# A change to a kernel

A Trainium2 kernel in raw Bass. Each change is traced through the code before it is run; then its result is given, and at the end why.

## The inputs

From the reference program:

~~~python
D_MODEL = 1024
BATCH = 1
SEQ = 256
DEPTH = 1
CHUNK = 64
N_META = 16
BLOCK = math.gcd(N_META, CHUNK)
N_MIXERS = 2
N_LAYERS_A = (DEPTH + N_MIXERS - 1) // N_MIXERS
N_LAYERS_B = DEPTH // N_MIXERS
EPS = 1e-6
D_FF = 2816
A_HEADS = 8
A_DK = D_MODEL // 2 // A_HEADS
A_DV = D_MODEL // A_HEADS
A_CONV = 4
A_QK = A_HEADS * A_DK
A_V = A_HEADS * A_DV
A_COLS = 2 * A_QK + 2 * A_V + 2 * A_HEADS
B_HEADS = 8
B_DK = 128
B_DV = D_MODEL // B_HEADS
B_F = B_HEADS * B_DK
B_I = B_HEADS * B_DV
B_COLS = 2 * B_F + 2 * B_I
DEPTH_2 = 2
HEAD_DIM = 64
N_ATT_HEADS = 8
ATT_WIDTH = N_ATT_HEADS * HEAD_DIM
N_CONV_GROUPS = 8
CONV_WIDTH = 512
MIX_WIDTH = ATT_WIDTH + CONV_WIDTH
IN_COLS = 4 * ATT_WIDTH + 4 * CONV_WIDTH
CONV_K = 3
DILATED_CONFIGS = ((128, 1), (512, 4), (2048, 16))
NUM_BUCKETS = 32
MAX_DISTANCE = 1024
Q_BLOCK = 128
_drawn_inputs = setup_inputs
def setup_inputs(seed=0):
    out = dict(first_inputs(seed))
    for name, value in second_inputs(seed + 1).items():
        if name != "x":
            out[name + "_2"] = value
    return out
def setup_inputs(seed=0):
    import zlib
    import numpy as np
    out = dict(_drawn_inputs(seed))
    spreads = {}
    factors = {'a_conv_b': 3.932, 'rel_bias_2': 3.425, 'post_norm_g_2': 4.11}
    for name, (base, spread) in spreads.items():
        noise = np.random.default_rng([zlib.crc32(name.encode()), seed]).standard_normal(out[name].shape)
        drawn = base * np.exp(spread * noise) if base else spread * noise
        out[name] = __import__('jax').numpy.asarray(drawn.astype(out[name].dtype))
    for name, factor in factors.items():
        out[name] = (out[name] * factor).astype(out[name].dtype)
    return out
~~~

## The kernel

This version passes the check below. Parts that the changes do not touch are left out, as marked.

~~~python
from contextlib import ExitStack
from functools import partial
import numpy as np
import concourse.bass as bass
from concourse import mybir
F32 = mybir.dt.float32
F32R = mybir.dt.float32r
ALU = mybir.AluOpType
ACT = mybir.ActivationFunctionType
AX_X = mybir.AxisListType.X
P = 128
D = 1024
KT = D // P
S = 256
NMETA = 16
T = S + NMETA
DFF = 2816
NF = DFF // P
NH = 8
EPS = 1e-6
NEG = -1.0e30
CH = 1024
NB_FFN = 2 * NF + NF
NB_A = 25 + 8
NB_L = 40
NCHUNK = 2 * NB_FFN + NB_A + 2 * NB_L
NADA = 48
V_NG = 0
V_CW = V_NG + 48
V_CB = V_CW + 32
V_BADA = V_CB + 8
V_PRE = V_BADA + 48
V_POST = V_PRE + 16
V_CW2 = V_POST + 16
V_C = V_CW2 + 24
V_GB = V_C + 8
NVEC = V_GB + 2
C_ID = 0
C_ONE = C_ID + 128
C_MASK = C_ONE + 128
C_E3 = C_MASK + 272
C_FOLD = C_E3 + 8
NCONST = C_FOLD + 128
def bucket_of(rel):
    n = np.abs(rel)
    nf = np.maximum(n, 1).astype(np.float32)
    large = 8 + (np.log(nf / np.float32(8)) / np.float32(np.log(1024 / 8)) * np.float32(8)).astype(np.int32)
    large = np.minimum(large, 15)
    return np.where(rel > 0, 16, 0) + np.where(n < 8, n, large)
def shape_constants():
# ... lines 51 to 57 left out
    c[:, C_FOLD:C_FOLD + 128] = np.tile(np.eye(32), (4, 4))
# ... lines 59 to 62 left out
    mult = (np.abs(rel) <= 64).astype(np.float64) + (rel % 4 == 0) + (rel % 16 == 0)
# ... lines 64 to 66 left out
class Eng:
    def __init__(self, sem):
        self.sem, self.n, self.ops, self.seen = sem, 0, [], {}
    def wait(self, *marks):
        for m in marks:
            if m is not None and self.seen.get(id(m[0]), 0) < m[1]:
                self.seen[id(m[0])] = m[1]
                self.ops.append((None, m))
    def __call__(self, fn, *after):
        self.wait(*after)
        self.n += 1
        self.ops.append((fn, (self.sem, 1)))
        return (self.sem, self.n)
    def quiet(self, fn, *after):
        self.wait(*after)
        self.ops.append((fn, None))
    def dma(self, fn, mark, *after):
        self.wait(*after)
        self.ops.append((fn, (mark[0], 16)))
        return mark
    def replay(self, eng):
        for fn, m in self.ops:
            if fn is None:
                eng.wait_ge(m[0], m[1])
            elif m is None:
                fn()
            else:
                fn().then_inc(m[0], m[1])
def build(nc, xT, wst, wada, vec, cst, tab, rb, outT):
    ctx = ExitStack()
    with ctx:
        def sb(name, shape, dt=F32, c=ctx):
            return c.enter_context(nc.sbuf_tensor(name, shape, dt))
        def sem(name):
            return ctx.enter_context(nc.semaphore(name))
        NRAW, NW, NADR = 5, 5, 3
        raw = sb("raw", [P, NRAW, CH])
        w1 = sb("w1", [P, NW, CH], F32R)
        w2 = sb("w2", [P, NW, CH], F32R)
        hT = sb("hT", [P, KT, T])
        u1 = sb("u1", [P, KT, T], F32R)
        u2 = sb("u2", [P, KT, T], F32R)
        yg = sb("yg", [P, KT, T])
        sq = sb("sq", [P, 4, T])
        sqa = sb("sqa", [P, 3, T])
        sqg = sb("sqg", [P, 2, T])
        hyg = sb("hyg", [P, 2, T])
        wts = sb("wts", [P, 24])
        dz = sb("dz", [P, 256], F32R)
        sums = sb("sums", [P, 12])
# ... lines 117 to 123 left out
        mod = sb("mod", [P, 48])
        part = sb("part", [P, 96])
        G2 = sb("G2", [P, 2, KT])
        GP2 = sb("GP2", [P, 2, KT])
        sst = sb("sst", [P, 4])
        rst = sb("rst", [P, 4])
        eps3 = sb("eps3", [P, 4])
        eps0 = sb("eps0", [P, 4])
        Bt = sb("Bt", [P, NH, 384])
        ps = ctx.enter_context(nc.psum_tensor("ps", [P, 8, 512], F32))
        se = {k: sem("s_" + k) for k in ("pe", "act", "dve", "pool")}
        pe, act, dve, pool = (Eng(se[k]) for k in ("pe", "act", "dve", "pool"))
        sp = Eng(None)
# ... lines 137 to 140 left out
        s_out, s_msk, s_fold = sem("s_out"), sem("s_msk"), sem("s_fold")
        ident = cs[:, C_ID:C_ID + 128]
        ones = cs[:, C_ONE:C_ONE + 128]
        drt = nc.dram_tensor("bias_rows", [NH, 512], F32)
        m_x = []
        def load_x(q):
            m_x.extend(2 * [sp.dma(partial(nc.sync.dma_start, hT[:, 2 * q:2 * q + 2, :], xT[:, 2 * q:2 * q + 2, :]),
                                   (s_x[q], 16))])
# ... lines 149 to 151 left out
        def load():
            c = st["load"]
            st["load"] += 1
            m = (s_raw[c % NRAW], 16 * (c // NRAW + 1))
            landed[c] = sp.dma(partial(nc.sync.dma_start, raw[:, c % NRAW, :], wst[c]), m, freed.get(c - NRAW))
        def advance(upto):
            while st["split"] <= min(upto, NCHUNK - 1):
                c = st["split"]
                st["split"] += 1
                while st["load"] < min(c + NRAW, NCHUNK):
                    load()
                r, a, b = raw[:, c % NRAW, :], w1[:, c % NW, :], w2[:, c % NW, :]
                m = upper[c] = act(partial(nc.scalar.copy, a, r), landed[c], used.get(c - NW))
                split[c] = freed[c] = dve(partial(nc.vector.tensor_tensor, b, r, a.bitcast(F32), ALU.subtract),
                                          m, landed[c], used.get(c - NW))
        def chunk(ahead=NW - 1):
            c = st["use"]
            st["use"] += 1
            if ahead:
                advance(c + ahead)
            pe.wait(split[c])
            return c
        def done_chunk(c, mark):
            used[c] = mark
        free = {b: None for b in range(8)}
        rot = [0]
        def take():
            b = rot[0] % 4
            rot[0] += 1
            return b
        def tile_products(out, c, kt, x1, x2, first, last, mark):
            o = (kt % 8) * P
            a, b = w1[:, c % NW, o:o + P], w2[:, c % NW, o:o + P]
            pe.quiet(partial(nc.tensor.matmul, out, a, x1, start=first, stop=False))
            pe.quiet(partial(nc.tensor.matmul, out, a, x2, start=False, stop=False))
            f = partial(nc.tensor.matmul, out, b, x1, start=False, stop=last)
            return pe(f) if mark else pe.quiet(f)
        HB = 3
        ready = []
        def head(x1, x2, n, high, low, order=range(KT), hook=None, nb=HB):
            c_ = [chunk(0 if i else NW - 1) for i in range(nb)]
            b_ = [take() for _ in range(nb)]
# ... lines 194 to 214 left out
            for b, c in zip(b_, c_):
                m = tile_products(ps[:, b, 0:n], c, kt, x1[:, kt, :], x2[:, kt, :], False, True, True)
                done_chunk(c, m)
                ready.append((b, m))
        def block(x1, x2, n, mid=None, at=KT - 2, ahead=NW - 1):
            if ready:
                return ready.pop(0)
# ... lines 222 to 230 left out
            return b, m
        def row_of_tiles(n_out, n_k, x1, x2, n, evac, after, paired=True):
            t = 0
            c = None
            if n_k == KT:
                head(x1, x2, n, *after)
                for j in range(n_out):
                    evac(j, *block(x1, x2, n, partial(early_sums, n, paired) if late or j == n_out - 1 else None))
                return
            for j in range(n_out):
                b = take()
                pe.wait(free[b])
                for kt in range(n_k):
                    if j == n_out - 1 and n == T and kt in (8, 12, 16):
                        first_boundary_sums(kt // 4 - 2)
                    elif j == n_out - 1 and n == S and kt == n_k // 2:
                        early_sums(n, paired)
                    pe.wait(after[kt] if j == 0 else None)
                    if t % 8 == 0:
                        c = chunk()
                    end = t % 8 == 7 or kt == n_k - 1
                    m = tile_products(ps[:, b, 0:n], c, t, x1[:, kt, :], x2[:, kt, :], kt == 0, kt == n_k - 1, end)
                    if t % 8 == 7:
                        done_chunk(c, m)
                    t += 1
                evac(j, b, m)
# ... lines 257 to 259 left out
        def ada_load():
            k = ad["load"]
            ad["load"] += 1
            adr = sb_adr[k // 24]
            ada_land[k] = sp.dma(partial(nc.sync.dma_start, adr[:, k % NADR, :], wada[k]),
                                 (s_ada[k % NADR], 16 * (k // NADR + 1)), ada_used.get(k - NADR))
# ... lines 266 to 278 left out
        def ada_fold(third, acc, tr):
            a = slice(1024 * third, 1024 * third + 1024)
            m = dve(partial(nc.vector.transpose, tr[:, a], acc[:, a]), acc_m[third])
            part_m[third] = dve(partial(nc.vector.tensor_reduce, part[:, 32 * third:32 * third + 32],
                                        tr[:, a].rearrange("p (c f) -> p c f", f=32), AX_X, ALU.add),
                                m, part_m.get("used"))
        def ada_sums(l):
            pe.wait(free[4], m_fold, *[part_m[t] for t in range(3)])
            m = pe(partial(nc.tensor.matmul, ps[:, 4, 256:352], cs[:, C_FOLD:C_FOLD + 128], part[:, :], start=True,
                           stop=True))
            part_m["used"] = m
            for a in range(4):
                p = slice(32 * a, 32 * a + 32)
                mm = dve(partial(nc.vector.tensor_tensor, mod[p, 24 * l:24 * l + 24], ps[p, 4, 256 + a:352:4],
                                 vc[p, V_BADA + 24 * l:V_BADA + 24 * l + 24], ALU.add), m, m_vec)
            free[4] = mod_m[l] = mm
        def warm(count):
            pe.wait(free[4], m_cst)
            for _ in range(count):
                pe.quiet(partial(nc.tensor.matmul, ps[:, 4, 0:128], ones, ones, start=True, stop=True))
        def dense(count):
            pe.wait(free[4], m_dz)
            for _ in range(count):
                pe.quiet(partial(nc.tensor.matmul, ps[:, 4, 0:256], dz[:, 0:128], dz[:, :], start=True, stop=True))
        mod_m, part_m = {}, {}
        sqr, sgr, hyr = [None] * 4, [None] * 2, [None] * 2
        state = {"sqi": 0}
        def tok_tiles(n):
            return [(0, 128), (128, 256)] + ([(256, 272)] if n == T else [])
        def sum_tiles(n):
            return [(16, 144), (144, 272), (0, 16)] if n == T else [(0, 128), (128, 256)]
        SUM_Y, SUM_G, SUM_C = (0, 2, 4), (1, 3, 5), (0, 1, 2)
        def column_sums(bank, src, n, w, cols, first, last, *after):
            pe.wait(*after, free[bank] if first else None)
            tt = sum_tiles(n)
            nw = w[1] - w[0]
            for j, (a, e) in enumerate(tt):
                f = partial(nc.tensor.matmul, ps[0:e - a, bank, cols[j]:cols[j] + nw], src[:, a:e],
                            wts[:, w[0]:w[1]], start=(first and j == 0), stop=last, skip_group_check=True)
                m = pe(f) if j == len(tt) - 1 else pe.quiet(f)
            return m
        W_ONE, W_TWO = (0, 1), (1, 2)
        late = []
        def evac_tile(src, n, off, k, gain, gw, after, paired):
            i, i2 = state["sqi"] % 4, state["sqi"] % 2
            state["sqi"] += 1
# ... lines 325 to 337 left out
                def row_sums():
                    sqr[i] = state["sum"] = column_sums(7, sq[:, i, :], n, w, SUM_Y, k == 0, last, q)
# ... lines 340 to 362 left out
            else:
# ... lines 364 to 371 left out
                c = dve(partial(nc.vector.scalar_tensor_tensor, hyg[:, i2, 0:n], src, gain, h, ALU.mult,
                                ALU.mult), q, hyr[i2])
                hyr[i2] = state["sum_c"] = column_sums(5, hyg[:, i2, :], n, W_TWO, SUM_C, False, True, c)
            return act(to_yg, after, c)
        def early_sums(n, paired):
            while late:
                late.pop(0)()
            if "ya" in state:
                column_sums(7, sqa[:, 0, :], n, W_ONE, SUM_Y, True, False, state.pop("ya"))
                state["early"] = (pe.sem, pe.n)
                if paired:
                    state["early"] = column_sums(7, sqa[:, 1, :], n, W_ONE, SUM_G, False, False, state["ga"])
        def first_boundary_sums(part):
            if part == 0:
                state["early"] = column_sums(7, sqa[:, 0, :], T, W_ONE, SUM_Y, True, False, state.pop("ya"))
            elif part == 1:
                state["early"] = column_sums(7, sqa[:, 1, :], T, W_ONE, SUM_G, False, False, state["ga"])
            else:
                state["early"] = column_sums(5, sqa[:, 2, :], T, W_TWO, SUM_C, True, False, state["ca"])
        def spread(bank, n, col, m):
            for j, (a, e) in enumerate(sum_tiles(n)):
                mm = pe(partial(nc.tensor.transpose, ps[:, bank, a:e], col[0:e - a, j:j + 1].broadcast_to([e - a, P]),
                                cs[0:e - a, C_ID:C_ID + e - a]), m, free[bank])
            return mm
        def rms_broadcast(n):
            tt = sum_tiles(n)
            nt = len(tt)
            m = dve(partial(nc.vector.tensor_scalar, sst[:, 0:2], ps[:, 7, 0:4:2], EPS, None, ALU.add),
                    state["sum"], state.get("pow"))
            if nt == 3:
                m = dve(partial(nc.vector.tensor_scalar, sst[0:16, 2:3], ps[0:16, 7, 4:5], EPS, None, ALU.add))
            free[7] = m
            m = state["pow"] = pool(partial(nc.gpsimd.tensor_tensor, rst[:, 0:nt], sst[:, 0:nt], eps3[:, 0:nt],
                                            ALU.pow), m, m_eps, state.get("bc"))
            warm(3)
            state["bc"] = spread(6, n, rst, m)
            return state["bc"]
        def rms_pair(n, eps_of=None):
            nt = len(sum_tiles(n))
            if eps_of is None:
                m = dve(partial(nc.vector.tensor_scalar, sst[:, 0:2], ps[:, 7, 0:4:2], EPS, None, ALU.add),
                        state["sum"], state.get("pow"))
            else:
                m = dve(partial(nc.vector.tensor_tensor, sst[:, 0:2], ps[:, 7, 0:4:2], eps_of[:, 0:2], ALU.add),
                        state["sum"], state.get("pow"))
                m = dve(partial(nc.vector.tensor_tensor, sst[0:16, 2:3], ps[0:16, 7, 4:5], eps_of[0:16, 2:3],
                                ALU.add))
            m1 = state["pow"] = pool(partial(nc.gpsimd.tensor_tensor, rst[:, 0:nt], sst[:, 0:nt], eps3[:, 0:nt],
                                             ALU.pow), m, m_eps, state.get("bc"))
            mc = dve(partial(nc.vector.tensor_copy, sums[:, 0:4], ps[:, 7, 0:4]))
            if nt == 3:
                mc = dve(partial(nc.vector.tensor_copy, sums[0:16, 4:6], ps[0:16, 7, 4:6]))
            free[7] = mc
            mc = dve(partial(nc.vector.tensor_copy, sums[:, 6:8], ps[:, 5, 0:2]), state["sum_c"])
            if nt == 3:
                mc = dve(partial(nc.vector.tensor_copy, sums[0:16, 8:9], ps[0:16, 5, 2:3]))
            free[5] = mc
            if n == T:
                bias_rows(0)
                dense(1)
            else:
                dense(4)
            r1 = spread(6, n, rst, m1)
            rows = [P, P, 16]
            dve.wait(mc, m1)
            for j in range(nt):
                p = rows[j]
                g, c = SUM_G[j], 6 + SUM_C[j]
                mt = dve(partial(nc.vector.scalar_tensor_tensor, sst[0:p, j:j + 1], sums[0:p, g:g + 1],
                                 rst[0:p, j:j + 1], sums[0:p, c:c + 1], ALU.mult, ALU.add))
            dve.wait(mt)
            for j in range(nt):
                p = rows[j]
                mt = dve(partial(nc.vector.scalar_tensor_tensor, msh[0:p, j:j + 1], sst[0:p, j:j + 1],
                                 rst[0:p, j:j + 1], msh[0:p, j:j + 1], ALU.mult, ALU.add), state.get("pow2"))
            mt = dve(partial(nc.vector.tensor_scalar, msh[:, 0:nt], msh[:, 0:nt], EPS, None, ALU.max), mt)
            m2 = state["pow2"] = pool(partial(nc.gpsimd.tensor_tensor, rst2[:, 0:nt], msh[:, 0:nt], eps3[:, 0:nt],
                                              ALU.pow), mt, state.get("bc2"))
            if n == T:
                bias_rows(1)
                dense(3)
            else:
                dense(6)
            r2 = spread(5, n, rst2, m2)
            state["bc"], state["bc2"] = r1, r2
            return r1, r2
        tmpr = [None] * 4
        ustate = {"use": None}
        um, um1 = {}, {}
        def normalise(n, off, gain, shift, r_mark, h_marks, extra=None, step=None, bank=6):
            out = []
            for k in range(KT):
# ... lines 464 to 466 left out
                m = dve(partial(nc.vector.scalar_tensor_tensor,
                    tmp[:, i, 0:n], hT[:, k, off:off + n], gain(k), ps[:, bank, 0:n], ALU.mult, ALU.mult),
                    r_mark, h_marks[k], tmpr[i], extra)
                last = m
                if shift is None:
                    a = act(partial(nc.scalar.copy, u1[:, k, 0:n], tmp[:, i, 0:n]), m, ustate["use"])
                    out.append((k, i, a, None))
                else:
                    a = act(partial(nc.scalar.activation, u1[:, k, 0:n], tmp[:, i, 0:n], ACT.Identity,
                                                                  bias=shift(k)), m, ustate["use"])
                    out.append((k, i, a, shift(k)))
                um1[k] = a
                if k >= 1:
                    low(out, n)
            free[bank] = last
            low(out, n)
            return None
        def add_and_normalise(n, off, ygm, hm, gain, shift, extra=None, eps_of=None):
            r1, r2 = rms_pair(n, eps_of)
            mul, res = {}, {}
            def scaled(k):
                if k < KT:
                    mul[k] = dve(partial(nc.vector.tensor_tensor, yg[:, k, 0:n], yg[:, k, 0:n], ps[:, 6, 0:n],
                                         ALU.mult), r1, ygm[k])
                    if k == KT - 1:
                        free[6] = mul[k]
            def added(k):
                if k < KT:
                    eng, e = (dve, nc.vector) if k in (0, 4) else (pool, nc.gpsimd)
                    res[k] = eng(partial(e.tensor_tensor, hT[:, k, off:off + n], hT[:, k, off:off + n],
                                         yg[:, k, 0:n], ALU.add), mul[k], hm[k])
            def step(k):
                if k == 0:
                    scaled(0)
                    added(0)
                scaled(k + 1)
                added(k + 1)
            normalise(n, off, gain, shift, r2, res, extra, step, 5)
            return [res[k] for k in range(KT)]
        def low(out, n):
            k, i, a, s = out.pop(0)
            if s is None:
                m = dve(partial(nc.vector.tensor_tensor, u2[:, k, 0:n], tmp[:, i, 0:n],
                                                        u1[:, k, 0:n].bitcast(F32), ALU.subtract), a)
            else:
                m = dve(partial(nc.vector.scalar_tensor_tensor, u2[:, k, 0:n], tmp[:, i, 0:n], s,
                                                               u1[:, k, 0:n].bitcast(F32), ALU.add,
                                                               ALU.subtract), a)
            tmpr[i] = m
            um[k] = m
        first, r0 = {}, tmp[:, 2, :]
        def first_input(k):
            g = vc[:, V_NG + k:V_NG + k + 1]
            um1[k] = act(partial(nc.scalar.mul, u1[:, k, :], hT[:, k, :], g), m_x[k], m_vec)
            um[k] = dve(partial(nc.vector.scalar_tensor_tensor, u2[:, k, :], hT[:, k, :], g,
                                u1[:, k, :].bitcast(F32), ALU.mult, ALU.subtract), um1[k], m_x[k], m_vec)
# ... lines 523 to 536 left out
                first["sq"] = sqr[p] = dve(partial(nc.vector.tensor_tensor, sq[:, i, :], sq[:, p, :], sq[:, i, :],
                                                   ALU.add), q, first["sq"])
        def first_sums():
            i = (KT - 1) % 4
            state["early"] = column_sums(7, sqa[:, 0, :], T, W_ONE, SUM_Y, True, False, first["acc"], m_wts)
            m = sqr[i] = column_sums(7, sq[:, i, :], T, W_ONE, SUM_Y, False, True, first["sq"])
            m = dve(partial(nc.vector.tensor_scalar, sst[:, 0:2], ps[:, 7, 0:4:2], EPS, None, ALU.add), m)
            m = dve(partial(nc.vector.tensor_scalar, sst[0:16, 2:3], ps[0:16, 7, 4:5], EPS, None, ALU.add))
            free[7] = m
            dve.wait(m)
            dve(partial(nc.vector.tensor_copy, msh[:, 0:3], sst[:, 0:3]))
            dve(partial(nc.vector.tensor_scalar, eps0[:, 0:3], sst[:, 0:3], EPS, None, ALU.mult))
            first["pow"] = state["pow"] = pool(partial(nc.gpsimd.tensor_tensor, rst[:, 0:3], sst[:, 0:3],
                                                       eps3[:, 0:3], ALU.pow), m, m_eps)
        def first_spread():
            m = state["bc"] = spread(6, T, rst, first["pow"])
            first["r"] = free[6] = dve(partial(nc.vector.tensor_copy, r0, ps[:, 6, 0:T]), m)
# ... lines 554 to 559 left out
        m_cst = sp.dma(partial(nc.sync.dma_start, cs[:, 0:C_MASK], cst[:, 0:C_MASK]), (s_in[0], 16))
        m_eps = pool(partial(nc.gpsimd.memset, eps3[:, :], -0.5))
# ... lines 562 to 576 left out
        W_MIX = 6
        def gain_weight(c, g, n=1):
            dve(partial(nc.vector.scalar_tensor_tensor, wts[:, c + 1:c + 2 * n:2], g, 1.0 / D, g, ALU.mult, ALU.mult),
                (dve.sem, dve.n))
            return (c, c + 2)
# ... lines 582 to 599 left out
        m_rb = sp.dma(partial(nc.sync.dma_start, rbs[32:40, :], cst[32:40, C_ID + 32:C_ID + 40]), (s_in[4], 32))
        def bias_rows(half):
            if half == 0:
                br_m["bank"] = take()
            b, a = br_m["bank"], slice(256 * half, 256 * half + 256)
            pe.wait(m_tb, m_rb, free[b])
            m = pe(partial(nc.tensor.matmul, ps[0:8, b, a], rbs[:, :], tb[:, a], start=True, stop=True,
                           skip_group_check=True))
            if half == 1:
                m = free[b] = act(partial(nc.scalar.copy, brow, ps[0:8, b, :]), m)
                dst = bass.AP(tensor=drt, offset=0, ap=[[512, NH], [1, 512]])
                br_m["d"] = sp.dma(partial(nc.sync.dma_start, dst, brow), (s_in[5], 16), m)
        def bias_tile(h, w):
            src = bass.AP(tensor=drt, offset=512 * h, ap=[[1, P], [1, 384]])
            return sp.dma(partial(nc.sync.dma_start, Bt[:, h, :], src), (s_in[5], 32 + 16 * h), w)
        br_m = {}
        def first_blocks(x1, x2):
            out = []
            def f(w, c, kt, x, **kw):
                return partial(nc.tensor.matmul, ps[:, b, 0:T], w[:, c % NW, kt * P:kt * P + P], x[:, kt, :], **kw)
            for c in range(2):
# ... lines 621 to 641 left out
                out.append((b, m))
            def sums():
                pe.wait(m_cst)
                first_sums()
            out.append(block(x1, x2, T, sums, ahead=2))
            out.append(block(x1, x2, T, first_spread, KT - 4, 3))
            return out
        def ffn(n, gh_of, guard, hm, off, gw):
            fx = ExitStack()
            h1 = sb(f"h1_{n}", [P, NF, n], F32R, fx)
# ... lines 652 to 664 left out
            dve.wait(guard)
            sp.wait(guard)
            for _ in range(NADR):
                ada_load()
            def finish():
                j, m = pend.pop(0)
                i = j % 2
                a = act(partial(nc.scalar.copy, h1[:, j, :], hf[:, i, :]), m)
                hmk[j] = hfr[i] = dve(partial(nc.vector.tensor_tensor, h2[:, j, :], hf[:, i, :],
                                                                 h1[:, j, :].bitcast(F32), ALU.subtract), a)
# ... lines 675 to 679 left out
            for j in range(NF):
# ... lines 681 to 688 left out
                if n == T:
                    z = free[bg] = dve(partial(nc.vector.tensor_tensor, zg[:, i, :], ps[:, bg, 0:n], r0, ALU.mult),
                                       mg, first["r"], sir[i])
                    s = sir[i] = act(partial(nc.scalar.activation, si[:, i, :], zg[:, i, :], ACT.Silu), z, hfr[i])
                m = free[bu] = dve(partial(nc.vector.tensor_tensor, hf[:, i, :], si[:, i, :], ps[:, bu, 0:n],
                                                                   ALU.mult), s, mu, hfr[i])
                pend.append((j, m))
                if len(pend) > 1:
                    finish()
            ustate["use"] = mu
            finish()
            act.wait(m_gh)
            def evac(j, b, mk):
                while j < 4 and 0 < ad["use"] % 24 < ((17, 20, 22, 24) if n == T else (22, 23, 24, 24))[j]:
                    ada_step(acc)
                if 3 <= j < 6:
                    ada_fold(j - 3, acc, sb_adr[-1].rearrange("p a c -> p (a c)"))
                if j == 6:
                    ada_sums(0 if n == T else 1)
                free[b] = ygm[j] = evac_tile(ps[:, b, 0:n], n, off, j, gh_of(j), gw, mk, True)
            ygm = {}
            row_of_tiles(KT, NF, h1, h2, n, evac, hmk)
            return ygm
        def add_back(n, off, ygm, hm):
            r = rms_broadcast(n)
            res, mul = {}, {}
            def add(k):
                eng, e = (pool, nc.gpsimd) if k in (1, 3, 5) else (dve, nc.vector)
                res[k] = eng(partial(e.tensor_tensor, hT[:, k, off:off + n], hT[:, k, off:off + n],
                                     yg[:, k, 0:n], ALU.add), mul[k], hm[k])
            for k in range(KT):
                mul[k] = dve(partial(nc.vector.tensor_tensor, yg[:, k, 0:n], yg[:, k, 0:n], ps[:, 6, 0:n],
                                     ALU.mult), r, ygm[k])
                if k:
                    add(k - 1)
            free[6] = mul[KT - 1]
            add(KT - 1)
            return [res[k] for k in range(KT)]
        def vg(i):
            return lambda k: vc[:, V_NG + 8 * i + k:V_NG + 8 * i + k + 1]
        hm = m_x
        ygm = ffn(T, lambda j: gh[:, j:j + 1], None, hm, 0, w_ffn[0])
        hm = add_and_normalise(T, 0, ygm, hm, vg(2), None, eps_of=eps0)
        m_G = {}
        ax = ExitStack()
        zp = sb("zp", [P, 2, T + 3], F32, ax)
        cv = sb("cv", [P, 2, T], F32, ax)
# ... lines 736 to 738 left out
        SW = sb("SW", [P, 4, 640], F32, ax)
# ... lines 740 to 758 left out
        act.wait((dve.sem, dve.n))
        pool.wait(pe_done, (act.sem, act.n), (dve.sem, dve.n))
        pool(partial(nc.gpsimd.memset, Vs[:, 2, :, :], 0.0))
        pool(partial(nc.gpsimd.memset, SW[:, :, 256:368], 0.0))
# ... lines 763 to 836 left out
        def gate_block(h):
            b, m = block(x1[:, :, 16:T], x2[:, :, 16:T], S)
            ogm[h] = free[b] = act(partial(nc.scalar.activation, og[:, h, :], ps[:, b, 0:S], ACT.Tanh, scale=0.5), m)
# ... lines 840 to 852 left out
        COL = [(0, 0, 0, 256, 128), (368, 368, 112, 256, 128), (256, 624, 240, 256, 16)]
# ... lines 854 to 916 left out
        def low_y():
            h, a = pend_y.pop(0)
            yw[h] = dve(partial(nc.vector.tensor_tensor, y2[:, h, :], og[:, h, :], y1[:, h, :].bitcast(F32),
                                ALU.subtract), a)
# ... lines 921 to 934 left out
        ygm = {}
        def last_outputs(i):
            if i in (1, 3):
                output((6, 7)[i // 2])
            elif i == 4:
                low_y()
        def evac_mix(gain, ygm, paired=True):
            def evac(j, b, mk_):
                free[b] = ygm[j] = evac_tile(ps[:, b, 0:S], S, 16, j, gain(j), None, mk_, paired)
            return evac
        row_of_tiles(KT, KT, y1, y2, S, evac_mix(vg(3), ygm), (yw1, yw, range(KT), last_outputs))
        hm = add_and_normalise(S, 16, ygm, hm, vg(4), None)
        guard = (pe.sem, pe.n)
        ygm = ffn(S, lambda j: gh[:, 8 + j:9 + j], guard, hm, 16, w_ffn[1])
        def layer_gains(l):
            dve.wait(mod_m[l])
            m_G = dve(partial(nc.vector.scalar_tensor_tensor,
                G2[:, l, :], mod[:, 24 * l + 8:24 * l + 16], 1.0, vc[:, V_PRE + 8 * l:V_PRE + 8 * l + 8],
                ALU.add, ALU.mult))
            m_G = dve(partial(nc.vector.tensor_tensor,
                GP2[:, l, :], mod[:, 24 * l + 16:24 * l + 24], vc[:, V_POST + 8 * l:V_POST + 8 * l + 8], ALU.mult))
            if l == 0:
                gain_weight(W_MIX, GP2[:, l, :], KT)
            return m_G
        def layer(l, ygm, hm):
            hm = add_and_normalise(S, 16, ygm, hm, lambda k: G2[:, l, k:k + 1],
                                   lambda k: mod[:, 24 * l + k:24 * l + k + 1], m_G[l])
            if l == 0:
                m_G[1] = layer_gains(1)
            ygm = {}
            lx = ExitStack()
            qk = sb(f"qk{l}", [P, 8, S], F32, lx)
            Vt = sb(f"Vt{l}", [P, 2, 512], F32, lx)
            sg = sb(f"sg{l}", [P, 4, S], F32, lx)
            Sb = sb(f"Sb{l}", [P, 4, 2, S], F32, lx)
            PT = sb(f"PT{l}", [P, 2, 2, S], F32, lx)
# ... lines 971 to 973 left out
            cw_ = sb(f"cw{l}", [P, 5, S], F32, lx)
            m1 = sb(f"m1{l}", [P, 8, S], F32R, lx)
            m2 = sb(f"m2{l}", [P, 8, S], F32R, lx)
            lx.close()
            pool.wait((pe.sem, pe.n))
            g = (pe.sem, pe.n)
            act.wait(g)
# ... lines 981 to 1008 left out
            def silu2(dst, b, m, w, wr=None):
                a = act(partial(nc.scalar.activation, w, ps[:, b, 0:S], ACT.Tanh, scale=0.5), m, wr)
                q = free[b] = dve(partial(nc.vector.scalar_tensor_tensor, dst, w, 1.0, ps[:, b, 0:S], ALU.add,
                                                                         ALU.mult), a)
                return q
# ... lines 1014 to 1034 left out
            def weights2(k):
                for h in (2 * k, 2 * k + 1):
                    i = h % 4
                    r_ = dve(partial(nc.vector.reciprocal, st_[:, i, 4:6], st_[:, i, 2:4]), ex[h])
                    for t in range(2):
                        nrm[h] = pool(partial(nc.gpsimd.tensor_scalar, Sb[:, i, t, :], Sb[:, i, t, :],
                                              st_[:, i, 4 + t:5 + t], None, ALU.mult), r_)
            def transposes(h):
                i = h % 4
                pe.wait(free[5], nrm[h])
                for j in range(2):
                    for t in range(2):
                        mt = pe(partial(nc.tensor.transpose,
                            ps[:, 5, S * j + 128 * t:S * j + 128 * t + 128], Sb[:, i, t, 128 * j:128 * j + 128],
                            ident))
                sbr[i] = mt
                ptm[h] = free[5] = act(partial(nc.scalar.copy, PT[:, h % 2, :, :],
                                                          ps[:, 5, :].rearrange("p (j q) -> p j q", q=S)),
                                   mt, ptr[h % 2])
            def values(k):
                pe.wait(ptm[2 * k], ptm[2 * k + 1], mV, free[6])
                for j in range(2):
                    for e in range(2):
                        h, hp = 2 * k + e, 64 * e
                        mo = pe(partial(nc.tensor.matmul, ps[hp:hp + 64, 6, 0:S], Vt[:, j, 64 * h:64 * h + 64],
                                        PT[:, e, j, :], start=j == 0, stop=j == 1, skip_group_check=True))
                ptr[0] = ptr[1] = mo
                dve.wait(mx.get(k - 2))
                m = free[6] = dve(partial(nc.vector.scalar_tensor_tensor,
                    at[:, k % 2, :], sg[:, k, :], 0.5, ps[:, 6, S - 1::-1], ALU.mult, ALU.mult), mo, sgm[k])
                todo.append(partial(split_mix, k, at[:, k % 2, :], m))
            def split_mix(k, src, m):
                a = act(partial(nc.scalar.copy, m1[:, k, :], src), m)
                mx1[k] = a
                mx[k] = pool(partial(nc.gpsimd.tensor_tensor, m2[:, k, :], src, m1[:, k, :].bitcast(F32),
                                     ALU.subtract), a)
                return mx[k]
# ... lines 1072 to 1075 left out
            def split_conv(j, m):
                cm["x"] = split_mix(4 + j, cw_[:, 2, :], m)
            wr = None
            for at_ in range(21):
# ... lines 1080 to 1100 left out
                if part == 0:
                    cm["u"] = free[b] = act(partial(nc.scalar.copy, cw_[:, 0, :], ps[:, b, 0:S]), m, cm.get("cu"))
                elif part == 1:
                    cm["cu"] = free[b] = dve(partial(nc.vector.tensor_tensor, cu[:, 1:S + 1], cw_[:, 0, :],
                                                     ps[:, b, 0:S], ALU.mult), m, cm["u"], cm.get("t"))
                    m = dve(partial(nc.vector.tensor_scalar, cw_[:, 1, :], cu[:, 0:S], cwt(0), None, ALU.mult),
                            cm["cu"])
                    m = dve(partial(nc.vector.scalar_tensor_tensor, cw_[:, 1, :], cu[:, 1:S + 1], cwt(1),
                                    cw_[:, 1, :], ALU.mult, ALU.add), m)
                    cm["t"] = dve(partial(nc.vector.scalar_tensor_tensor, cw_[:, 1, :], cu[:, 2:S + 2], cwt(2),
                                          cw_[:, 1, :], ALU.mult, ALU.add), m)
                elif part == 2:
                    cm["b"] = free[b] = dve(partial(nc.vector.scalar_tensor_tensor, cw_[:, 2, :], cw_[:, 1, :], 0.5,
                                                    ps[:, b, 0:S], ALU.mult, ALU.mult), m, cm["t"], cm.get("x"))
                else:
                    dve.wait(cm.get("p"))
                    wr = silu2(cw_[:, 3, :], b, m, cw_[:, 4, :], wr)
                    m = cm["p"] = pool(partial(nc.gpsimd.tensor_tensor, cw_[:, 2, :], cw_[:, 2, :], cw_[:, 3, :],
                                               ALU.mult), wr, cm["b"])
                    cm["x"] = None
                    todo.append(partial(split_conv, j, m))
            ustate["use"] = (pe.sem, pe.n)
            row_of_tiles(KT, KT, m1, m2, S, evac_mix(lambda j: GP2[:, l, j:j + 1], ygm, l == 0),
                         (mx1, mx, (0, 1, 2, 4, 5, 6, 3, 7)), l == 0)
            return ygm, hm
        m_G[0] = layer_gains(0)
        ygm, hm = layer(0, ygm, hm)
        ygm, hm = layer(1, ygm, hm)
        hm = add_back(S, 16, ygm, hm)
        for i, (a, e) in enumerate(((0, 3), (3, 6), (6, 8))):
            m = sp.dma(partial(nc.sync.dma_start, outT[:, a:e, :], hT[:, a:e, 16:T]), (s_out, 16 * (i + 1)),
                       *hm[a:e])
        sp.wait(m)
        with nc.Block() as blk:
            @blk.sync
            def _(e):
                sp.replay(e)
            @blk.tensor
            def _(e):
                pe.replay(e)
            @blk.vector
            def _(e):
                dve.replay(e)
            @blk.scalar
            def _(e):
                act.replay(e)
            @blk.gpsimd
            def _(e):
                pool.replay(e)
def kernel(x, meta_tokens, norm_gains, ffn_w_in, ffn_w_out, a_w_in, a_conv_w, a_conv_b, a_gate_b, a_w_out,
           b_w_in, b_f_bias, b_lb_raw, b_g_norm, b_w_out, c_2, w_ada_2, b_ada_2, pre_norm_g_2, w_in_2, conv_w_2,
           rel_bias_2, w_out_2, post_norm_g_2):
    import concourse.bacc as bacc
    from concourse.bass_utils import run_bass_kernel_spmd
    A = np.asarray
    def cols(w):
        w = A(w)
        n = w.shape[1] // P
        return w.reshape(KT, P, n, P).transpose(2, 1, 0, 3).reshape(n, P, CH)
    def tiles(w):
        w = A(w)
        k = w.shape[0] // P
        t = w.reshape(k, P, KT, P).transpose(2, 0, 1, 3).reshape(k * KT // 8, 8, P, P)
        return t.transpose(0, 2, 1, 3).reshape(-1, P, CH)
    def ffn_chunks(i):
        g = cols(A(ffn_w_in)[0, i])
        gu = np.stack([g[:NF], g[NF:]], 1).reshape(2 * NF, P, CH)
        return [gu, tiles(A(ffn_w_out)[0, i])]
    aw = A(a_w_in)[0]
    gate = np.zeros((D, P), np.float32)
    gate[:, 0:8] = aw[:, 3072:3080]
    gate[:, 32:40] = aw[:, 3080:3088]
    parts = ffn_chunks(0)
    qkv = np.stack([cols(aw[:, 0:1024]), cols(aw[:, 1024:2048])], 1).reshape(16, P, CH)
    parts += [cols(gate), qkv, cols(aw[:, 2048:3072]), tiles(A(a_w_out)[0])]
    parts += ffn_chunks(1)
    for l in range(2):
        w = A(w_in_2)[l]
        parts.append(cols(w[:, 0:1024]))
        parts.append(w[:, 1024:1536].reshape(4, 2, P, 512).transpose(0, 2, 1, 3).reshape(4, P, CH))
        parts.append(cols(w[:, 1536:2048]))
        q = cols(w[:, 2048:4096]).reshape(4, 4, P, CH)
        parts.append(np.stack([q[0], q[2], q[1], q[3]], 1).reshape(16, P, CH))
        parts.append(tiles(A(w_out_2)[l]))
    wst = np.ascontiguousarray(np.concatenate(parts, 0))
    wada = np.ascontiguousarray(A(w_ada_2).reshape(2 * KT, P, 3, CH).transpose(0, 2, 1, 3).reshape(NADA, P, CH))
    def col(v):
        v = A(v)
        return v.reshape(-1, P).T
    gb = np.zeros((P, 2), np.float32)
    gb[0:8, 0] = A(a_gate_b)[0, 0:8]
    gb[0:8, 1] = A(a_gate_b)[0, 8:16]
    vec = np.concatenate([col(A(norm_gains)[0]), col(A(a_conv_w)[0]), col(a_conv_b), col(b_ada_2),
                          col(pre_norm_g_2), col(post_norm_g_2), col(conv_w_2), col(c_2), gb], 1)
    h = np.concatenate([A(meta_tokens), A(x)[0]], 0)
    xT = np.ascontiguousarray(h.T.reshape(KT, P, T).transpose(1, 0, 2))
    c, tab = shape_constants()
    arrays = {"xT": xT, "wst": wst, "wada": wada, "vec": np.ascontiguousarray(vec), "cst": c, "tab": tab,
              "rb": np.ascontiguousarray(A(rel_bias_2))}
    nc = bacc.Bacc("TRN2", target_bir_lowering=False, num_devices=1)
    aps = [nc.dram_tensor(k, list(v.shape), F32, kind="ExternalInput").ap() for k, v in arrays.items()]
    out = nc.dram_tensor("outT", [P, KT, S], F32, kind="ExternalOutput").ap()
    build(nc, *aps, out)
    r = run_bass_kernel_spmd(nc, [arrays], core_ids=[0])
    o = r.results[0]["outT"]
    return np.ascontiguousarray(o.transpose(2, 1, 0).reshape(S, D)[None])
~~~

## The check

Each version is built for the chip and then run in the instruction-level simulator with its race detector on. The run must end, and the outputs must be finite and agree with the reference within bounds. A version can fail by a data race, a semaphore race, a deadlock, NaN or inf, wrong values, a read of memory that it has not written, or a refusal by the build. The simulator fills memory that was never written with NaN and refuses most reads of bytes that still belong to an earlier tile. The race detector takes semaphore waits and drains, with what follows from them, as order. Queue order serves between TensorE's matmuls and transposes, except in the row-tile case below; on another engine it does not order a compute instruction's write after an earlier compute instruction's read, whatever the distance. It also counts as data races, when nothing orders them, two engines on one PSUM bank and 32-partition quadrant, reads included; two matmuls from different row tiles of one tiling mode into one bank and quadrant; and two Pool instructions in which different Q7 cores both read or both write the same 16 partitions, the cores being counted from each operand's start partition. A wait on an engine's compute instruction covers its earlier compute instructions. Most reads of SBUF or PSUM bytes last written under another tensor's name are refused, padding included.

## Change 1, to the kernel above

~~~diff
--- before.py
+++ after.py
@@ -393,20 +393,7 @@
                 mm = pe(partial(nc.tensor.transpose, ps[:, bank, a:e], col[0:e - a, j:j + 1].broadcast_to([e - a, P]),
                                 cs[0:e - a, C_ID:C_ID + e - a]), m, free[bank])
             return mm
-        def rms_broadcast(n):
-            tt = sum_tiles(n)
-            nt = len(tt)
-            m = dve(partial(nc.vector.tensor_scalar, sst[:, 0:2], ps[:, 7, 0:4:2], EPS, None, ALU.add),
-                    state["sum"], state.get("pow"))
-            if nt == 3:
-                m = dve(partial(nc.vector.tensor_scalar, sst[0:16, 2:3], ps[0:16, 7, 4:5], EPS, None, ALU.add))
-            free[7] = m
-            m = state["pow"] = pool(partial(nc.gpsimd.tensor_tensor, rst[:, 0:nt], sst[:, 0:nt], eps3[:, 0:nt],
-                                            ALU.pow), m, m_eps, state.get("bc"))
-            warm(3)
-            state["bc"] = spread(6, n, rst, m)
-            return state["bc"]
-        def rms_pair(n, eps_of=None):
+        def rms_pair(n, eps_of=None, fill=None):
             nt = len(sum_tiles(n))
             if eps_of is None:
                 m = dve(partial(nc.vector.tensor_scalar, sst[:, 0:2], ps[:, 7, 0:4:2], EPS, None, ALU.add),
@@ -429,6 +416,9 @@
             if n == T:
                 bias_rows(0)
                 dense(1)
+            elif fill:
+                fill(0)
+                dense(1)
             else:
                 dense(4)
             r1 = spread(6, n, rst, m1)
@@ -449,6 +439,9 @@
                                               ALU.pow), mt, state.get("bc2"))
             if n == T:
                 bias_rows(1)
+                dense(3)
+            elif fill:
+                fill(1)
                 dense(3)
             else:
                 dense(6)
@@ -481,8 +474,8 @@
             free[bank] = last
             low(out, n)
             return None
-        def add_and_normalise(n, off, ygm, hm, gain, shift, extra=None, eps_of=None):
-            r1, r2 = rms_pair(n, eps_of)
+        def add_and_normalise(n, off, ygm, hm, gain, shift, extra=None, eps_of=None, fill=None):
+            r1, r2 = rms_pair(n, eps_of, fill)
             mul, res = {}, {}
             def scaled(k):
                 if k < KT:
@@ -709,21 +702,6 @@
             ygm = {}
             row_of_tiles(KT, NF, h1, h2, n, evac, hmk)
             return ygm
-        def add_back(n, off, ygm, hm):
-            r = rms_broadcast(n)
-            res, mul = {}, {}
-            def add(k):
-                eng, e = (pool, nc.gpsimd) if k in (1, 3, 5) else (dve, nc.vector)
-                res[k] = eng(partial(e.tensor_tensor, hT[:, k, off:off + n], hT[:, k, off:off + n],
-                                     yg[:, k, 0:n], ALU.add), mul[k], hm[k])
-            for k in range(KT):
-                mul[k] = dve(partial(nc.vector.tensor_tensor, yg[:, k, 0:n], yg[:, k, 0:n], ps[:, 6, 0:n],
-                                     ALU.mult), r, ygm[k])
-                if k:
-                    add(k - 1)
-            free[6] = mul[KT - 1]
-            add(KT - 1)
-            return [res[k] for k in range(KT)]
         def vg(i):
             return lambda k: vc[:, V_NG + 8 * i + k:V_NG + 8 * i + k + 1]
         hm = m_x
@@ -956,9 +934,81 @@
             if l == 0:
                 gain_weight(W_MIX, GP2[:, l, :], KT)
             return m_G
+        ygf = yg[:, :, :].rearrange("p k t -> p (k t)")
+        grow = sq[:, :, :].rearrange("p k t -> p (k t)")[:, 0:D]
+        last = {}
+        def gain_rows(half):
+            b = take()
+            pe.wait(m_G[1], free[b])
+            for j in range(4):
+                k = 4 * half + j
+                m = pe(partial(nc.tensor.transpose, ps[:, b, 128 * j:128 * j + 128],
+                               GP2[:, 1, k:k + 1].broadcast_to([P, P]), ident))
+            last["g"] = free[b] = act(partial(nc.scalar.copy, grow[:, 512 * half:512 * half + 512], ps[:, b, :]), m)
+        def token_outputs(m1, m2, mx1, mx, hm):
+            order = (0, 1, 2, 4, 5, 6, 3, 7)
+            bank = [[take(), take()] for _ in range(2)]
+            done = {}
+            def products(i, c, t):
+                kt = order[i]
+                pe.wait(mx1[kt], mx[kt])
+                x, y = m1[:, kt, 128 * t:128 * t + 128], m2[:, kt, 128 * t:128 * t + 128]
+                for hf in range(2):
+                    a, b = w1[:, c % NW, 512 * hf:512 * hf + 512], w2[:, c % NW, 512 * hf:512 * hf + 512]
+                    out = ps[:, bank[t][hf], :]
+                    pe.quiet(partial(nc.tensor.matmul, out, x, a, start=i == 0, stop=False))
+                    pe.quiet(partial(nc.tensor.matmul, out, x, b, start=False, stop=False))
+                    done[t, hf] = pe(partial(nc.tensor.matmul, out, y, a, start=False, stop=i == KT - 1))
+                return done[t, 1]
+            def rows_of_h(t):
+                for k in range(KT):
+                    b = 4 + 2 * t + k // 4
+                    if k % 4 == 0:
+                        pe.wait(free[b], m_cst)
+                    last["h", t] = pe(partial(nc.tensor.transpose, ps[:, b, 128 * (k % 4):128 * (k % 4) + 128],
+                                              hT[:, k, 16 + 128 * t:144 + 128 * t], ident), hm[k])
+            junk = hyg[:, :, :].rearrange("p k t -> p (k t)")[:, 0:512]
+            st4 = sums[:, 0:4]
+            def finish(t):
+                gy = [ygf[:, 1024 * t + 512 * hf:1024 * t + 512 * hf + 512] for hf in range(2)]
+                for hf in range(2):
+                    src = ps[:, bank[t][hf], :]
+                    q = act(partial(nc.scalar.activation, junk, src, ACT.Square, scale=1.0 / 32,
+                                    accum_out=st4[:, 2 * t + hf:2 * t + hf + 1]), done[t, hf])
+                    g = dve(partial(nc.vector.tensor_tensor, gy[hf], src, grow[:, 512 * hf:512 * hf + 512], ALU.mult),
+                            done[t, hf], last["g"])
+                m = dve(partial(nc.vector.scalar_tensor_tensor, sst[:, t:t + 1], st4[:, 2 * t:2 * t + 1], EPS,
+                                st4[:, 2 * t + 1:2 * t + 2], ALU.add, ALU.add), q, state.get("pow"))
+                m = state["pow"] = pool(partial(nc.gpsimd.tensor_tensor, rst[:, t:t + 1], sst[:, t:t + 1],
+                                                eps3[:, t:t + 1], ALU.pow), m, m_eps, state.get("bc"))
+                dve.wait(g, m)
+                for hf in range(2):
+                    m = dve(partial(nc.vector.scalar_tensor_tensor, gy[hf], gy[hf], rst[:, t:t + 1],
+                                    ps[:, 4 + 2 * t + hf, :], ALU.mult, ALU.add), last["h", t])
+                    n_ = 2 * t + hf + 1
+                    m = sp.dma(partial(nc.sync.dma_start, outT[128 * t:128 * t + 128, 512 * hf:512 * hf + 512], gy[hf]),
+                               (s_out, 16 * n_), m)
+                return m
+            pe.wait(*[free[b] for b2 in bank for b in b2])
+            early = KT - NW
+            for i in range(early):
+                c = chunk()
+                products(i, c, 0)
+                done_chunk(c, products(i, c, 1))
+            cc = []
+            for i in range(early, KT):
+                cc.append(chunk())
+                products(i, cc[-1], 0)
+            rows_of_h(0)
+            finish(0)
+            for i, c in enumerate(cc):
+                products(early + i, c, 1)
+            rows_of_h(1)
+            return finish(1)
         def layer(l, ygm, hm):
             hm = add_and_normalise(S, 16, ygm, hm, lambda k: G2[:, l, k:k + 1],
-                                   lambda k: mod[:, 24 * l + k:24 * l + k + 1], m_G[l])
+                                   lambda k: mod[:, 24 * l + k:24 * l + k + 1], m_G[l],
+                                   None, gain_rows if l else None)
             if l == 0:
                 m_G[1] = layer_gains(1)
             ygm = {}
@@ -1120,16 +1170,14 @@
                     cm["x"] = None
                     todo.append(partial(split_conv, j, m))
             ustate["use"] = (pe.sem, pe.n)
-            row_of_tiles(KT, KT, m1, m2, S, evac_mix(lambda j: GP2[:, l, j:j + 1], ygm, l == 0),
-                         (mx1, mx, (0, 1, 2, 4, 5, 6, 3, 7)), l == 0)
+            if l == 1:
+                return None, token_outputs(m1, m2, mx1, mx, hm)
+            row_of_tiles(KT, KT, m1, m2, S, evac_mix(lambda j: GP2[:, l, j:j + 1], ygm),
+                         (mx1, mx, (0, 1, 2, 4, 5, 6, 3, 7)))
             return ygm, hm
         m_G[0] = layer_gains(0)
         ygm, hm = layer(0, ygm, hm)
-        ygm, hm = layer(1, ygm, hm)
-        hm = add_back(S, 16, ygm, hm)
-        for i, (a, e) in enumerate(((0, 3), (3, 6), (6, 8))):
-            m = sp.dma(partial(nc.sync.dma_start, outT[:, a:e, :], hT[:, a:e, 16:T]), (s_out, 16 * (i + 1)),
-                       *hm[a:e])
+        _, m = layer(1, ygm, hm)
         sp.wait(m)
         with nc.Block() as blk:
             @blk.sync
@@ -1181,7 +1229,10 @@
         parts.append(cols(w[:, 1536:2048]))
         q = cols(w[:, 2048:4096]).reshape(4, 4, P, CH)
         parts.append(np.stack([q[0], q[2], q[1], q[3]], 1).reshape(16, P, CH))
-        parts.append(tiles(A(w_out_2)[l]))
+        if l == 0:
+            parts.append(tiles(A(w_out_2)[l]))
+        else:
+            parts.append(A(w_out_2)[l].reshape(KT, P, D)[[0, 1, 2, 4, 5, 6, 3, 7]])
     wst = np.ascontiguousarray(np.concatenate(parts, 0))
     wada = np.ascontiguousarray(A(w_ada_2).reshape(2 * KT, P, 3, CH).transpose(0, 2, 1, 3).reshape(NADA, P, CH))
     def col(v):
@@ -1199,8 +1250,7 @@
               "rb": np.ascontiguousarray(A(rel_bias_2))}
     nc = bacc.Bacc("TRN2", target_bir_lowering=False, num_devices=1)
     aps = [nc.dram_tensor(k, list(v.shape), F32, kind="ExternalInput").ap() for k, v in arrays.items()]
-    out = nc.dram_tensor("outT", [P, KT, S], F32, kind="ExternalOutput").ap()
+    out = nc.dram_tensor("outT", [S, D], F32, kind="ExternalOutput").ap()
     build(nc, *aps, out)
     r = run_bass_kernel_spmd(nc, [arrays], core_ids=[0])
-    o = r.results[0]["outT"]
-    return np.ascontiguousarray(o.transpose(2, 1, 0).reshape(S, D)[None])
+    return np.ascontiguousarray(r.results[0]["outT"][None])
~~~

### Trace

1. The hunks, in order.
- `rms_broadcast` is removed (bank 7 read, `sst`, `rst`, `warm(3)`, `spread(6)`).
- `rms_pair` gains `fill`: `fill(0)`, `dense(1)` and `fill(1)`, `dense(3)` replace `dense(4)` and `dense(6)`.
- `add_and_normalise` passes `fill` on.
- `add_back` is removed (`yg`, `hT`, bank 6).
- New views: `ygf` on `yg`, `grow` on `sq`, `junk` on `hyg`, `st4` on `sums`.
- `gain_rows` transposes `GP2[:, 1]` into a rotating bank and copies it to `grow`.
- `token_outputs` uses banks 0-3 for matmuls and 4-7 for transposes of `hT`, and stores on `s_out`.
- `layer(1)` passes `gain_rows` and ends in `token_outputs`. Layer 0 keeps `row_of_tiles` with `paired` at its default.
- Host: layer 1 `w_out_2` becomes 8 row chunks in permuted order, and `outT` becomes `[S, D]`.

2. Removed waits and arguments. The waits of `add_back` guarded `hT`, `yg` and bank 6 for the old stores; the new stores read `gy` and wait on the DVE mark `m`. For layer 0, `l == 0` was True and `paired=True` is the default. The call `m_G[l], None, gain_rows if l else None` maps to `extra`, `eps_of`, `fill`, as intended.

3. `gain_rows`. `m_G[1]` is set inside `layer(0)`, before the call. PE waits on `m_G[1], free[b]`, and four transposes fill columns 0-127 up to 384-511 of one bank. The broadcast column `GP2[:, 1, k]` gives `grow[p, 128k+q] = GP2[q, 1, k]`, the gain of feature `128k+q`. `grow` is 1024 of 4·272 = 1088 floats.
- Is `sq` still being read when ACT writes `grow`? The PE row sums that read `sq` come before the transposes, and ACT waits on `m`, which covers them.
- For half 0, earlier DVE reads of `sq` precede the squares the last sum waited on. The squares lie in `evac_tile`, partly left out.
- `free[b]` is set to the ACT copy, so the bank is handed back properly.

4. Weights and values. The reshape gives 8 chunks of `[P, 1024]`, the same count as `tiles`, so `NCHUNK` holds. Chunk `i` holds k-tile `order[i]`, and `products` uses `kt = order[i]`. `matmul(out, x, a)` computes `x.T @ a`, shape `[128 tokens, 512]`, exactly one bank. The three terms are `x·a + x·b + y·a`, with `start=i == 0` on the first and `stop` at i = 7. The scale gives (y/32)² summed = Σy²/1024, the mean over D. Both halves plus `EPS` are raised to −0.5, then `gy·rst + h` matches the old formula.

5. Chunk slots. `early = 8 − 5 = 3`. Call the first chunk c0; the last, c0+7, is `NCHUNK − 1`.
- At i = 0, `advance(c0+4)` waits on `used.get(c0−1)`, from the previous block.
- At i = 1 and 2 it splits c0+5 and c0+6, waiting on `used[c0]` and `used[c0+1]`, both set by `done_chunk`.
- At i = 3 it splits c0+7 and waits on `used[c0+2]`, also set.
- From i = 4 `min(upto, NCHUNK − 1)` stops further splits.
Chunks c0+3 to c0+7 sit in five distinct slots and stay intact for the t = 1 pass, so the missing `done_chunk` costs nothing.

6. Bank choice. Four `take()` calls give four distinct banks out of 0-3, and PE waits on all their `free` marks. `rows_of_h(0)` writes banks 4 and 5, `rows_of_h(1)` banks 6 and 7, each after `free[b]`. `free[5]` is the last `PT` copy and `free[6]` the last `values` read. During `finish(0)` PE goes on to `bank[1]`, then 6 and 7, while ACT and DVE read `bank[0]`, 4 and 5, each after its own PE mark. PE against the readers is clean. The final read of `ps[:, 4 + 2t + hf]` waits on `last["h", t]`.

7. The two readers of `src` in `finish`. For t = 0, hf = 0, `src = ps[:, bank[0][0], :]`, all 128 partitions.
- ACT: `q = act(... junk, src, ACT.Square ...), done[t, hf])`.
- DVE: `g = dve(... gy[hf], src, grow..., ALU.mult), done[t, hf], last["g"])`.
Does anything put one after the other? `last["g"]` is the ACT copy in `gain_rows(1)`, issued long before `q`. DVE's first wait on `q` comes after the hf loop, at the `sst` instruction, when both `g` are already issued. ACT holds no wait on `g`. DVE's earlier waits on ACT marks all name instructions issued before `q`. Both engines are released by the same PE mark `done[0, 0]` and read the same bank on all four quadrants. The Trainium skill, "PSUM — Partial Sum Buffer", states that a ScalarE read together with a VectorE read on one bank and quadrant raises a collision. The check counts that pair as a data race, reads included. The same unordered pair recurs for hf = 1 and for both halves at t = 1.

8. Neighbours on ACT. The two Square activations for hf = 0 and 1 both write `junk` with only PE marks between them. That is a second unordered same-engine pair, write after write, met just after the one in step 7. For t = 1 ACT again waits only on `done[1, hf]`.

9. First reads under each name. `st4` columns 0-3 are written by `accum_out`, and the wait on the last `q` covers both halves. `eps3` was set by the memset behind `m_eps`. `gy` spans `ygf[0:2048]` of 2176 floats and is written by `g` before it is read, with `dve.wait(g, m)` between.
- Earlier Pool reads of `yg` in `added` are covered, since `normalise` on DVE waited on `res`.
- `hT[:, k, 144:272]` at t = 1 ends at T = 272, and each transpose waits on `hm[k]`.
- Each DVE instruction takes one PSUM tensor input, and Pool touches only SBUF.

10. Stores. Four DMAs increment `s_out` by 16 each, with marks 16, 32, 48, 64. The only wait is `sp.wait(m)` at 64, the full count, which no partial set of increments can meet. The four quarters of `outT` are disjoint and cover 256 × 1024.

11. Weighing. Chunk order, slots, values, semaphores and first reads close on printed lines, and no new allocation is made. The fault in step 7 is structural: ACT and DVE read `ps[:, bank[0][0], :]` with no wait or drain between them, on every schedule. It is met in the first trip of `finish(0)`, ahead of the `junk` pair of step 8. The forecast is a data race, a PSUM bank conflict between the Square activation and the gain multiply.

Verdict before the run: it fails with a data race (chance of passing: 3 in 100).

### Result

The version failed with a data race.

~~~text
PsumBankConflict: PSUM bank conflict (core 0): Activation READ(ps) and the earlier DVE READ(ps) both use PSUM bank 1, partitions 0-31, and nothing orders them: the earlier instruction is DVE instruction #932 and engine Activation is only synchronized with DVE instructions through #931.
Prior Instruction I-9537 : DVE TensorTensor wait:S[s_pe]>=564 out=[dt.float32@yg_set:[[2176, 128], [1, 512]]] in=[dt.float32@ps_set+512:[[4096, 128], [1, 512]], dt.float32@sq_set:[[1088, 128], [1, 512]]] op=AluOpType.mult  update:S[s_dve]++1
Current Instruction I-10932 : ACT Activation wait:S[s_pe]>=564 out=[dt.float32@hyg_set:[[544, 128], [1, 512]], dt.float32@sums_set:[[12, 128], [1, 1]]] in=[dt.float32@ps_set+512:[[4096, 128], [1, 512]], 0, 0.03125, 0] func=ActivationFunctionType.Square  update:S[s_act]++1
~~~

## Trying a fix

Step 7 found this: DVE #932 (I-9537, into `yg`) and the `ACT.Square` (I-10932, into `hyg`) both wait only for `s_pe` 564 and read PSUM bank 1. The gain multiply needs a wait on `q`. The `junk` pair of step 8 needs an ACT mark as well.

~~~diff
--- before.py
+++ after.py
@@ -974,8 +974,9 @@
                 for hf in range(2):
                     src = ps[:, bank[t][hf], :]
-                    q = act(partial(nc.scalar.activation, junk, src, ACT.Square, scale=1.0 / 32,
-                                    accum_out=st4[:, 2 * t + hf:2 * t + hf + 1]), done[t, hf])
+                    q = last["q"] = act(partial(nc.scalar.activation, junk, src, ACT.Square, scale=1.0 / 32,
+                                                accum_out=st4[:, 2 * t + hf:2 * t + hf + 1]),
+                                        done[t, hf], last.get("q"))
                     g = dve(partial(nc.vector.tensor_tensor, gy[hf], src, grow[:, 512 * hf:512 * hf + 512], ALU.mult),
-                            done[t, hf], last["g"])
+                            done[t, hf], last["g"], q)
                 m = dve(partial(nc.vector.scalar_tensor_tensor, sst[:, t:t + 1], st4[:, 2 * t:2 * t + 1], EPS,
                                 st4[:, 2 * t + 1:2 * t + 2], ALU.add, ALU.add), q, state.get("pow"))
~~~

Each gain multiply now starts after the Square on its own bank, and the next Square reads another bank, so all four pairs are ordered. Each Square also waits for the previous one before it rewrites `junk`. Every new wait names an instruction already issued, so no cycle arises, and no space or value changes. What remains is a fault hidden behind the first, most likely in banks 4 to 7, whose earlier uses rest partly on left-out lines. Chance of passing: 87 in 100.

The patched version passed the check.

The run confirms that the wait on `q` orders both readers of each bank; the patched version was not run on a chip. The patch cures the fault. It gives up the overlap of a Square with the multiply on its own bank, and of one Square with the next. Letting `Square` wait on the multiply would also serve. No run left out only the `last.get("q")` wait, so that the `junk` pair "needs an ACT mark as well" is not proven.

## Why change 1 failed

The rule is the check's: two engines on one PSUM bank and quadrant are a race when nothing orders them, reads included. The Trainium skill, "PSUM — Partial Sum Buffer", agrees: such a pair raises `PSUM_COLLISION`, and colliding readers mostly get wrong data, so a chip would be harmed whenever the two reads overlap. Before the change these lines did not exist; `silu2` shows the safe form, its DVE read waiting on ACT's mark `a`.

The trace in hindsight. Step 7 decided it, and the run bears it out. Step 8's second suspicion, two Squares writing `junk` with only PE marks between them, was never run to a report; the patched version orders them with the wait on `last.get("q")`. Step 3 (DVE reads of `sq`) rested on left-out `evac_tile` lines, and step 9 on the left-out `step` call in `normalise`, so step 11's "close on printed lines" claims too much for the first reads. The patched version keeps what both steps judged, so the simulator accepts it; that settles nothing about the chip.

To carry over. When a change gives one PSUM bank and quadrant two readers on different engines, such as a ScalarE statistic and a VectorE multiply, check that waits or a drain, directly or through other instructions, put one after the other. A shared wait on the producing matmul does not order them.
